# Decoder layer with top-k indexed attention, SiLU feed-forward and layer norms

A Trainium2 kernel in raw Bass, and a series of changes to it. Each change is traced through the code, then its result is given.

The kernel runs one decoder layer over 256 tokens, held as two tiles of 128 partitions. The sync queue streams weights into `raw` and `raw_in`. The scalar engine copies each piece to a high part, the vector engine (or Pool, for `MORE`) subtracts to get the low part, and the tensor engine sums three products of these parts in the PSUM banks of `acc`. Counting semaphores order the engines: `hi_done` and `lo_done` number the splits, `pe_used`, `acc_full` and `ffn_full` free buffers and announce sums, and `taken`, `res_done` and others report what has been read out. After the down projection the vector engine adds the residual into `xn` (into `acc` for token tile 1's last chunk) and gathers statistics. It then normalizes the rows, with part of token tile 1's shift formed by matmuls into `tp`, and the sync queue stores chunks as `y_done` rises.

## The inputs

The reference program's inputs, by name, type and shape:

~~~text
x: float32 [1, 256, 2048]
l0_w_in: float32 [2048, 848]
l0_q_norm: float32 [512]
l0_kv_norm: float32 [256]
l0_w_uq: float32 [512, 2048]
l0_w_qidx: float32 [512, 1024]
l0_w_uk: float32 [16, 128, 256]
l0_w_uv: float32 [16, 256, 128]
l0_w_out: float32 [2048, 2048]
l0_ln1_g: float32 [2048]
l0_ln1_b: float32 [2048]
l0_ffn_gate: float32 [2048, 5632]
l0_ffn_up: float32 [2048, 5632]
l0_ffn_down: float32 [5632, 2048]
l0_ln2_g: float32 [2048]
l0_ln2_b: float32 [2048]
l1_w_in: float32 [2048, 6160]
l1_w_gk_up: float32 [16, 1024]
l1_b_gk: float32 [1024]
l1_head_norm: float32 [512]
l1_w_out: float32 [2048, 2048]
l1_ln1_g: float32 [2048]
l1_ln1_b: float32 [2048]
l1_ffn_gate: float32 [2048, 5632]
l1_ffn_up: float32 [2048, 5632]
l1_ffn_down: float32 [5632, 2048]
l1_ln2_g: float32 [2048]
l1_ln2_b: float32 [2048]
~~~

## The kernel

This version passes the check below. Parts that the changes do not touch are left out, as marked.

~~~python
from contextlib import ExitStack
import numpy as np
import concourse.bass as bass
from concourse import mybir
F32 = mybir.dt.float32
F32R = mybir.dt.float32r
ACT = mybir.ActivationFunctionType
ALU = mybir.AluOpType
AX = mybir.AxisListType
P = 128
D = 2048
S = 256
TOK = S // P
KD = D // P
Q_RANK = 512
KV_RANK = 256
IDX_DIM = 64
IDX_HEADS = 16
HEADS = 16
HD = 128
TOPK = min(256, S // 4)
FFN = 5632
KF = FFN // P
ALPHA = 2.0 ** 0.25
EPS = 1e-5
ATTN_SCALE = HD ** -0.5
IDX_SCALE = (IDX_HEADS ** -0.5) * (IDX_DIM ** -0.5)
W_IN = Q_RANK + KV_RANK + IDX_DIM + IDX_HEADS
KQ = Q_RANK // P
KV = KV_RANK // P
GH = 4
GROUPS = HEADS // GH
KEYS = S + P
MASKED = 1e30
NOT_CAUSAL = -3.0e38
TAKEN = -3.4e38
NOT_TAKEN = -3.2e38
RAW_ELEMS = 2048
HALF = RAW_ELEMS // 2
RING = 4
IN_COLS = S + W_IN
IN_SLOTS = 7
IN_RING = 3
IN_HELD = 6
IN_CUT = S + Q_RANK
TWO_PARTS = 4
IN_SPLITS = KD + TWO_PARTS
WARM = 5
TURN_AT = 2
TURN_OUT = (4, 5, 6, 7)
R_QIDX = IN_SPLITS // 2
R_GROUP = 12
R_OUT = R_GROUP + 2 * GROUPS
R_FFN = R_OUT + KD
R_DOWN = R_FFN + 2 * KF
POOL_NORM = HEADS - GH
EARLY = 6
TILE_AFTER = (6, 10)
PIECE_OF = {s: s + EARLY for s in range(4 * GROUPS - EARLY)}
MORE = range(2 * R_GROUP + 4, 2 * R_GROUP + 8)
SPLIT_OF = {s: 2 * R_GROUP + 10 + s for s in range(10)}
SPLIT_OF.update({13: 2 * R_OUT + 4, 15: 2 * R_OUT + 5, 17: 2 * R_OUT + 6, 18: 2 * R_OUT + 7})
RELU = 3
CHUNKS = D // 512
LAST_ORDER = (3, 0, 1, 2)
GC = 512
COL_GROUPS = D // GC
OUT_K = HALF // GC
OUT_HALVES = KD // OUT_K
DOWN_K = (2, 1) * 4 + (2, 2) * 8
DOWN_BLOCKS = len(DOWN_K) // 2
DOWN_K0 = tuple(sum(DOWN_K[:h]) for h in range(len(DOWN_K)))
HELD = len(DOWN_K) - 2 * RING
M_PIECE = (1, 1, 2, 2)
M_PER_GROUP = sum(M_PIECE)
M_GROUP = 4
M_OUT = M_GROUP + GROUPS * M_PER_GROUP
M_DOWN = M_OUT + COL_GROUPS
def first_bank(s):
    g, j = divmod(s, 4)
    return M_GROUP + M_PER_GROUP * g + sum(M_PIECE[:j])
FC = 2 * P
TILES = FFN // FC
TILE_HALVES = KD // 2
GU_EARLY = 5
T1_CHUNKS = (2, 3, 0, 1)
T1_HALVES = (4, 5, 6, 7, 0, 1, 2, 3)
USED_FFN = KD - 1 + (OUT_HALVES - 1) * COL_GROUPS
USED_DOWN = USED_FFN + 3 + (TILE_HALVES - 1) * (TILES - 1)
AFTER_IN = {R_QIDX: IN_SPLITS - 3, R_QIDX + 1: IN_SPLITS - 2, R_QIDX + 2: IN_SPLITS, R_QIDX + 3: IN_SPLITS}
def in_parts(k):
    if k < TWO_PARTS:
        return (2 * k, 0, IN_CUT), (2 * k + 1, IN_CUT, IN_COLS)
    return ((k + TWO_PARTS, 0, IN_COLS),)
def fills(r):
    return (r - R_QIDX) // RING + 1
def layer_kernel(nc, a):
    ctx = ExitStack()
    with ctx:
        def sb(name, shape, dt=F32):
            return ctx.enter_context(nc.sbuf_tensor(name, shape, dt))
        def sem(name):
            return ctx.enter_context(nc.semaphore(name))
# ... lines 104 to 110 left out
        xn = sb("xn", [P, TOK, D])
        ident = sb("ident", [P, P])
        diag = sb("diag", [P, P])
        sig = sb("sig", [P, TOK, FC])
        hid = sb("hid", [P, TOK, FC])
        turned = sb("turned", [P, 2, S])
        stats = sb("stats", [P, TOK, COL_GROUPS * 6])
        small = sb("small", [P, 28])
        def at(base):
            offset = [base]
            def place(name, shape, dt=F32):
                t = nc.alloc_sbuf_tensor_at(name, shape, dt, offset=offset[0])
                offset[0] += int(np.prod(shape[1:])) * 4
                return t
            return place
# ... lines 126 to 159 left out
        PROJ = Q_RANK + KV_RANK + 2 * IDX_DIM + IDX_HEADS
# ... lines 161 to 164 left out
        qidx_t = place("qidx_t", [P, IDX_HEADS * IDX_DIM // P, S])
        sq = place("sq", [P, Q_RANK])
        not_causal = place("not_causal", [P, KEYS])
        masked = place("masked", [P, P])
        rms_g = place("rms_g", [P, KQ + KV])
        ln1_rows = at(base_r + (KF * 2 * S - 2 * D) * 4)("ln1_rows", [P, 2, D])
        ln2_rows = at(base_a)("ln2_rows", [P, 2, D])
        ssq = small[:, 0:4]
        rms_v = small[:, 4:8]
        rstd4 = small[:, 8:12]
        rms_r = small[:, 24:28]
        mean_var = small[:, 12:16]
        ln_v = small[:, 16:18]
        ln_s = small[:, 18:20]
        ln_r = small[:, 20:22]
        table_in = sb("table_in", [P, 2])
        row_min = sb("row_min", [P, 2, TOK])
        row_sum = sb("row_sum", [P, 2, TOK])
        row_inv = sb("row_inv", [P, 2, TOK])
        acc = ctx.enter_context(nc.psum_tensor("acc", [P, 4, 512], F32))
        tp = ctx.enter_context(nc.psum_tensor("tp", [P, 4, 512], F32))
        raw_full = [sem(f"raw_full{i}") for i in range(RING)]
        in_first = sem("in_first")
        in_full = [sem(f"in_full{i}") for i in range(IN_SLOTS)]
        warm_set = sem("warm_set")
        table_set = sem("table_set")
        rms_full = sem("rms_full")
        xn_full = sem("xn_full")
        ln1_rows_full = sem("ln1_rows_full")
# ... lines 194 to 230 left out
        pv_full = sem("pv_full")
        o_hi = sem("o_hi")
        o_lo = sem("o_lo")
        res_done = sem("res_done")
        stat_done = sem("stat_done")
        aggr_done = sem("aggr_done")
        var_done = sem("var_done")
        sqrt_done = sem("sqrt_done")
        diag_done = sem("diag_done")
        shift_full = sem("shift_full")
        y_gained = sem("y_gained")
        rstd_done = sem("rstd_done")
        x1_scaled = sem("x1_scaled")
        x1_done = sem("x1_done")
        xt_full = sem("xt_full")
        xt_hi = sem("xt_hi")
        xt_lo = sem("xt_lo")
# ... lines 248 to 260 left out
        def flat(name):
            return a[name].rearrange("n p e -> (n p) e")
        w_out_rows, w_gu_rows, w_down_rows = flat("w_out"), flat("w_gu"), flat("w_down")
        def used_out(g, h):
            n = OUT_HALVES - 1
            return (pe_used, KD - 1 + n * g + h + 1) if h < n else (acc_full, M_OUT + g + 1)
        def used_ffn(i, h):
            n = TILE_HALVES - 1
            return (pe_used, USED_FFN + 3 + n * (i - 1) + h + 1) if h < n else (ffn_full, i + 1)
        def hid_of(i, x):
            tile = hid_flat[:, bass.ds(i * 4 * S, 4 * S)].rearrange("p (c x s) -> p c x s", c=2, x=2)
            return tile[:, :, x, :]
        def used_down(g, h):
            n = len(DOWN_K) - 1
            return (pe_used, USED_DOWN + n * g + h + 1) if h < n else (acc_full, M_DOWN + g + 1)
        def split_place(v):
            return (more_hi, more_lo) if v in MORE else (w_hi, w_lo)
        def before_split(v):
            if v < 2 * R_QIDX + RING or v in MORE:
                return None
            return used_static(v - RING if v - RING not in MORE else v - 2 * RING)
        values = (v_a[:, 0, :, :], v_a[:, 1, :, :], v_b)
        def used_static(v):
            if v < 2 * R_GROUP:
                return acc_full, v - 2 * R_QIDX + 1
            if v < 2 * R_OUT:
                return acc_full, first_bank(v - 2 * R_GROUP + 1)
            return used_out(*divmod(v - 2 * R_OUT, OUT_HALVES))
        @block.sync
        def _(sp):
            def load(r, slot, dst_elems, src):
                sp.wait_ge(lo_done, AFTER_IN.get(r, 2 * r - 6) if isinstance(r, int) else 2 * r - 6)
                sp.dma_start(raw[:, slot, 0:dst_elems], src).then_inc(raw_full[slot], 16)
            sp.dma_start(raw_in[:, 0, 0:IN_CUT], a["x_w"][0][:, 0:IN_CUT]).then_inc(in_first, 16)
            sp.dma_start(raw_in[:, 0, IN_CUT:IN_COLS], a["x_w"][0][:, IN_CUT:IN_COLS]).then_inc(in_full[0], 16)
            for k in range(1, KD):
                if k >= IN_SLOTS:
                    sp.wait_ge(lo_done, in_parts(k - IN_SLOTS)[-1][0] + 1)
                sp.dma_start(raw_in[:, k % IN_SLOTS, :], a["x_w"][k]).then_inc(in_full[k % IN_SLOTS], 16)
            def rows(dst, first, full):
                for n in range(2):
                    row = a["ln_rows"][first + n:first + n + 1, :].broadcast_to([P, D])
                    sp.dma_start(dst[:, n, :], row).then_inc(full, 16)
            for n in range(2):
                load(R_QIDX + n, (R_QIDX + n) % RING, RAW_ELEMS, a["w_qidx"][n])
            for g in range(GROUPS):
                r = R_GROUP + 2 * g
                load(r, r % RING, RAW_ELEMS, a["w_uq"][g])
                load(r + 1, (r + 1) % RING, RAW_ELEMS, a["w_ukv"][g])
                if g == 0:
                    sp.dma_start(xn[:], a["x"].rearrange("(t p) d -> p t d", p=P)).then_inc(xn_full, 16)
            with sp.Fori(0, COL_GROUPS) as g:
                for j in range(RING):
                    load(R_OUT + RING * g + j, j, RAW_ELEMS,
                         w_out_rows[bass.ds(g * P, P), j * RAW_ELEMS:(j + 1) * RAW_ELEMS])
            sp.wait_ge(pv_full, HEADS)
            rows(ln1_rows, 0, ln1_rows_full)
            with sp.Fori(0, TILES) as i:
                for j in range(RING):
                    load(R_FFN + RING * i + j, j, RAW_ELEMS,
                         w_gu_rows[bass.ds(i * P, P), j * RAW_ELEMS:(j + 1) * RAW_ELEMS])
            def load_down(g, b):
                k0, k1 = DOWN_K0[2 * b], DOWN_K0[2 * b] + DOWN_K[2 * b] + DOWN_K[2 * b + 1]
                load(R_DOWN + DOWN_BLOCKS * g + b, b % RING, (k1 - k0) * GC,
                     w_down_rows[bass.ds(g * P, P), k0 * GC:k1 * GC])
            for b in range(RING):
                load_down(0, b)
            sp.wait_ge(ffn_full, TILES)
            rows(ln2_rows, 2, ln2_rows_full)
            for b in range(RING, DOWN_BLOCKS):
                load_down(0, b)
            with sp.Fori(1, COL_GROUPS) as g:
                for b in range(DOWN_BLOCKS):
                    load_down(g, b)
            def store(t, c):
                sp.dma_start(a["out"][t * P:(t + 1) * P, c * 512:(c + 1) * 512],
                             xn[:, t, c * 512:(c + 1) * 512]).then_inc(out_done, 16)
            for t in range(TOK):
                for n, c in enumerate(range(CHUNKS) if t == 0 else LAST_ORDER):
                    sp.wait_ge(y_done, CHUNKS * t + n + 1)
                    store(t, c)
            sp.wait_ge(out_done, 16 * 8)
        @block.scalar
        def _(act):
            def load_table(func):
                act.activation(table_in[:, 1:2], table_in[:, 0:1], func)
            act.wait_ge(table_set, 1)
            load_table(ACT.Sqrt)
            def hi_in(k):
                slot = k % IN_SLOTS
                for v, c0, c1 in in_parts(k):
                    if v == 0:
                        act.wait_ge(in_first, 16)
                    else:
                        act.wait_ge(in_full[slot], 16 * (k // IN_SLOTS + 1))
                    if k < KD - IN_HELD:
                        if k >= IN_RING:
                            act.wait_ge(pe_used, k - IN_RING + 1)
                        dst = in_hi[:, k % IN_RING, c0:c1]
                    else:
                        dst = held_hi[:, k - KD + IN_HELD, c0:c1]
                    act.activation(dst, raw_in[:, slot, c0:c1], ACT.Copy).then_inc(hi_done, 1)
            def hi_static(v):
                r, half = divmod(v, 2)
                if half == 0:
                    act.wait_ge(raw_full[r % RING], 16 * fills(r))
                if before_split(v) is not None:
                    act.wait_ge(*before_split(v))
                act.activation(split_place(v)[0][:, v % RING, :], raw[:, r % RING, half * HALF:(half + 1) * HALF],
                               ACT.Copy).then_inc(hi_done, 1)
            def take(m, dst):
                act.wait_ge(acc_full, m + 1)
                src = acc[:, m % 4, :]
                if len(dst.shape) == 3:
                    src = src.rearrange("p (n s) -> p n s", s=S)
                act.activation(dst, src, ACT.Copy).then_inc(taken, 1)
            def take_qidx(m):
                take(m, qidx_t[:, 2 * m:2 * m + 2, :])
# ... lines 379 to 393 left out
            def square(n, src, width):
                if n > 0:
                    act.wait_ge(ssq_done, n)
                act.activation(sq[:, 0:width], src, ACT.Square,
                               accum_out=ssq[:, n:n + 1]).then_inc(ssq_done, 1)
            c_kv, c_idx = Q_RANK, Q_RANK + KV_RANK
            c_end = c_idx + 2 * IDX_DIM + IDX_HEADS
            def take_kv(t):
                act.wait_ge(in_kv_full, t + 1)
                act.activation(proj[:, t, c_kv:c_idx + IDX_DIM], acc[:, 2 * t + 1, 0:KV_RANK + IDX_DIM],
                               ACT.Copy).then_inc(proj_done, 1)
                act.activation(proj[:, t, c_idx + IDX_DIM:c_end], acc[:, 2 * t + 1, KV_RANK:W_IN - Q_RANK],
                               ACT.Copy).then_inc(proj_done, 1)
                act.wait_ge(proj_done, 2 * t + 1)
                square(TOK + t, proj[:, t, c_kv:c_idx], KV_RANK)
# ... lines 409 to 418 left out
            def c_hi_step(n):
                act.wait_ge(proj_t, n + 1)
                dst = cq_t[:, n, 0, :] if n < KQ else ckv_t[:, n - KQ, 0, :]
                act.activation(dst, tp[:, n % 4, (n // 4) * S:(n // 4 + 1) * S], ACT.Copy,
                               scale=rms_g[:, n:n + 1]).then_inc(c_hi, 1)
# ... lines 424 to 461 left out
            for s in range(HEADS + 4):
# ... lines 463 to 477 left out
                if s in SPLIT_OF:
                    hi_static(SPLIT_OF[s])
            def hi_loop(used, raw_count, half, slot, n=HALF, first=None):
                first = half * n if first is None else first
                if half == 0:
                    act.wait_ge(raw_full[slot], 16 * raw_count)
                act.wait_ge(*used)
                act.activation(w_hi[:, (2 * slot + half) % RING, 0:n], raw[:, slot, first:first + n],
                               ACT.Copy).then_inc(hi_done, 1)
            def out_half(h, g):
                hi_loop(used_out(g, h - 4) if h >= 4 else used_out(g - 1, h + 4), fills(R_OUT + h // 2) + g,
                        h % 2, h // 2)
# ... lines 490 to 492 left out
            def hi_static_to(dst, used, r, half):
                if half == 0:
                    act.wait_ge(raw_full[r % RING], 16 * fills(r))
                if used is not None:
                    act.wait_ge(*used)
                act.activation(dst, raw[:, r % RING, half * HALF:(half + 1) * HALF], ACT.Copy).then_inc(hi_done, 1)
            for h in range(OUT_HALVES):
                r = R_OUT + RING * (COL_GROUPS - 1) + h // 2
                if h < RING:
                    hi_static_to(out_hi[:, h, :], None, r, h % 2)
                else:
                    hi_static_to(w_hi[:, h - RING, :], used_out(COL_GROUPS - 2, h), r, h % 2)
            for j in range(GU_EARLY):
                hi_static_to(gu_hi[:, j, :], None, R_FFN + j // 2, j % 2)
            def sqrt_step(t, n):
                act.wait_ge(var_done, n)
                act.activation(ln_s[:, t:t + 1], ln_v[:, t:t + 1], ACT.Sqrt).then_inc(sqrt_done, 1)
            def turned_hi(t, n):
                c = T1_CHUNKS[n] if t == 1 else n
                act.wait_ge(xt_full, CHUNKS * t + n + 1)
                src = tp[:, c, :].rearrange("p (k s) -> p k s", s=P)
                act.activation(act_t[:, 4 * c:4 * c + 4, 0, t * P:(t + 1) * P], src, ACT.Copy).then_inc(xt_hi, 1)
            def late_hi(h):
                hi_static_to(w_hi[:, h % RING, :], used_out(COL_GROUPS - 1, h), R_FFN + h // 2, h % 2)
            load_table(ACT.Sqrt)
            sqrt_step(0, 1)
            turned_hi(0, 0)
            turned_hi(0, 1)
            turned_hi(0, 2)
            late_hi(5)
            turned_hi(0, 3)
# ... lines 524 to 528 left out
            def silu_step(i, c):
                act.wait_ge(ffn_full, i + 1)
                act.activation(sig[:], acc[:, 2 * c:2 * c + 2, 0:FC], ACT.Silu).then_inc(ffn_sig, 1)
            def hid_hi(i):
                act.wait_ge(ffn_turned, i + 1)
                act.activation(hid_of(i, 0), turned[:], ACT.Copy).then_inc(ffn_hi, 1)
            def ffn_tile(i, c):
                for h in range(TILE_HALVES):
                    used = used_ffn(i - 1, h + RING) if h < RING else used_ffn(i, h - RING)
                    hi_loop(used, fills(R_FFN + h // 2) + i, h % 2, h // 2)
                    if h == 3:
                        silu_step(i - 1, 1 - c)
                    if h == 6:
                        hid_hi(i - 1)
# ... lines 543 to 546 left out
            def down_half(h, g):
                n = len(DOWN_K)
                used = used_down(g, h - 4) if h >= 4 else \
                    used_ffn(TILES - 1, h + 4) if isinstance(g, int) and g == 0 else used_down(g - 1, h + n - 4)
                hi_loop(used, fills(R_DOWN + h // 2) + DOWN_BLOCKS // RING * g, h % 2, h // 2 % RING,
                        n=DOWN_K[h] * GC, first=h % 2 * HALF)
# ... lines 553 to 555 left out
                    silu_step(TILES - 1, 1)
                if h == 6:
                    hid_hi(TILES - 1)
            with act.Fori(1, COL_GROUPS - 1) as g:
                for h in range(len(DOWN_K)):
                    down_half(h, g)
            for h in range(HELD + RING):
                down_half(h, COL_GROUPS - 1)
            for h in range(HELD + RING, len(DOWN_K)):
                if h % 2 == 0:
                    act.wait_ge(raw_full[h // 2 % RING],
                                16 * fills(R_DOWN + DOWN_BLOCKS * (COL_GROUPS - 1) + h // 2))
                act.activation(down_hi[:, h - HELD - RING, 0:DOWN_K[h] * GC],
                               raw[:, h // 2 % RING, h % 2 * HALF:h % 2 * HALF + DOWN_K[h] * GC],
                               ACT.Copy).then_inc(hi_done, 1)
            load_table(ACT.Sqrt)
            sqrt_step(0, 3)
            sqrt_step(1, 4)
        @block.vector
        def _(dve):
            dve.memset(sig[:], 0.0).then_inc(warm_set, 1)
            def lo_in(k):
                for v, c0, c1 in in_parts(k):
                    dve.wait_ge(hi_done, v + 1)
                    if k < KD - IN_HELD:
                        hi_, lo_ = in_hi[:, k % IN_RING, c0:c1], in_lo[:, k % IN_RING, c0:c1]
                    else:
                        n = k - KD + IN_HELD
                        hi_, lo_ = held_hi[:, n, c0:c1], held_lo[:, n, c0:c1]
                    dve.tensor_tensor(lo_, raw_in[:, k % IN_SLOTS, c0:c1], hi_, ALU.subtract).then_inc(lo_done, 1)
            def lo_static(v):
                r, half = divmod(v, 2)
                dve.wait_ge(hi_done, v + 1)
                dve.tensor_tensor(w_lo[:, v % RING, :], raw[:, r % RING, half * HALF:(half + 1) * HALF],
                                  w_hi[:, v % RING, :], ALU.subtract).then_inc(lo_done, 1)
            for k in range(KD):
                lo_in(k)
            for half in range(2):
                lo_static(2 * R_QIDX + half)
            def rms_chain(n, width):
                cols = slice(TOK * n, TOK * n + TOK)
                mean, root, inv = rstd4[:, cols], rms_v[:, cols], rms_r[:, cols]
                dve.wait_ge(ssq_done, TOK * n + TOK)
                dve.tensor_scalar(mean, ssq[:, cols], 1.0 / width, EPS, ALU.mult, ALU.add).then_inc(rms_var, 1)
                dve.wait_ge(rms_sqrt, n + 1)
                dve.reciprocal(inv, root).then_inc(rms_inv, 1)
# ... lines 602 to 610 left out
            def c_lo_step(n):
                dve.wait_ge(c_hi, n + 1)
                hi_, lo_ = (cq_t[:, n, 0, :], cq_t[:, n, 1, :]) if n < KQ else \
                    (ckv_t[:, n - KQ, 0, :], ckv_t[:, n - KQ, 1, :])
                dve.scalar_tensor_tensor(out=lo_, in0=tp[:, n % 4, (n // 4) * S:(n // 4 + 1) * S],
                                         scalar=rms_g[:, n:n + 1], in1=hi_, op0=ALU.mult,
                                         op1=ALU.subtract).then_inc(c_lo, 1)
# ... lines 618 to 697 left out
            def lo_loop(v, half, slot, n=HALF, first=None):
                first = half * n if first is None else first
                dve.wait_ge(hi_done, v + 1)
                h = (2 * slot + half) % RING
                dve.tensor_tensor(w_lo[:, h, 0:n], raw[:, slot, first:first + n], w_hi[:, h, 0:n],
                                  ALU.subtract).then_inc(lo_done, 1)
            def residual(g, t, m0, n0):
                part = xn[:, t, g * GC:(g + 1) * GC]
                if t == 0:
                    dve.wait_ge(acc_t0_full, m0 - M_OUT + g + 1)
                else:
                    dve.wait_ge(acc_full, m0 + g + 1)
                dve.scalar_tensor_tensor(out=part, in0=part, scalar=ALPHA, in1=acc[:, 2 * (g % 2) + t, :],
                                         op0=ALU.mult, op1=ALU.add).then_inc(res_done, 1)
                dve.wait_ge(res_done, n0 + TOK * g + t + 1)
                dve.bn_stats(stats[:, t, 6 * g:6 * g + 6], part).then_inc(stat_done, 1)
            def lo_to(dst, src_hi, v, slot, half, n=HALF):
                dve.wait_ge(hi_done, v + 1)
                dve.tensor_tensor(dst, raw[:, slot, half * HALF:half * HALF + n], src_hi,
                                  ALU.subtract).then_inc(lo_done, 1)
            dve.wait_ge(xn_full, 16)
            for g in range(COL_GROUPS):
# ... lines 720 to 730 left out
            dve.scalar_tensor_tensor(out=acc[:, 3, :], in0=xn[:, 1, 3 * GC:4 * GC], scalar=ALPHA, in1=acc[:, 3, :],
                                     op0=ALU.mult, op1=ALU.add).then_inc(res_done, 1)
            for j in range(GU_EARLY):
                lo_to(gu_lo[:, j, :], gu_hi[:, j, :], 2 * R_FFN + j, j // 2, j % 2)
            def row_var(t, n):
                dve.wait_ge(stat_done, TOK * COL_GROUPS * ((n + 1) // 2) - 1 + t)
                dve.bn_aggr(mean_var[:, 2 * t:2 * t + 2], stats[:, t, :]).then_inc(aggr_done, 1)
                dve.wait_ge(aggr_done, n)
                dve.tensor_scalar(ln_v[:, t:t + 1], mean_var[:, 2 * t + 1:2 * t + 2], EPS, None, ALU.add)\
                   .then_inc(var_done, 1)
            def row_rstd(t, n):
                dve.wait_ge(sqrt_done, n)
                dve.reciprocal(ln_r[:, t:t + 1], ln_s[:, t:t + 1]).then_inc(rstd_done, 1)
                dve.wait_ge(rstd_done, n)
            def row_stats(t, n):
                row_var(t, n)
                row_rstd(t, n)
            def centre(t, c, rows_, scaled):
                part = xn[:, t, c * 512:(c + 1) * 512]
                src = acc[:, 3, :] if (t, c) == (1, 3) else part
                dve.scalar_tensor_tensor(out=part, in0=src, scalar=mean_var[:, 2 * t:2 * t + 1],
                                         in1=rows_[:, 0, c * 512:(c + 1) * 512], op0=ALU.subtract,
                                         op1=ALU.mult).then_inc(scaled, 1)
            def shift(t, c, rows_, scaled, done, n=None):
                part = xn[:, t, c * 512:(c + 1) * 512]
                dve.wait_ge(scaled, CHUNKS * t + (c if n is None else n) + 1)
                dve.scalar_tensor_tensor(out=part, in0=part, scalar=ln_r[:, t:t + 1],
                                         in1=rows_[:, 1, c * 512:(c + 1) * 512], op0=ALU.mult,
                                         op1=ALU.add).then_inc(done, 1)
            def normalize(t, rows_, scaled, done):
                for c in range(CHUNKS):
                    centre(t, c, rows_, scaled)
                    if c > 0:
                        shift(t, c - 1, rows_, scaled, done)
                shift(t, CHUNKS - 1, rows_, scaled, done)
            def turned_lo(t, n):
                c = T1_CHUNKS[n] if t == 1 else n
                dve.wait_ge(xt_hi, CHUNKS * t + n + 1)
                dve.tensor_tensor(act_t[:, 4 * c:4 * c + 4, 1, t * P:(t + 1) * P],
                                  tp[:, c, :].rearrange("p (k s) -> p k s", s=P),
                                  act_t[:, 4 * c:4 * c + 4, 0, t * P:(t + 1) * P], ALU.subtract).then_inc(xt_lo, 1)
            def late_lo(h):
                lo_loop(2 * R_FFN + h, h % 2, h // 2)
            def last_residual(n_acc, n_res):
                part = xn[:, 0, 3 * GC:4 * GC]
                dve.wait_ge(acc_t0_full, n_acc)
                dve.scalar_tensor_tensor(out=part, in0=part, scalar=ALPHA, in1=acc[:, 2, :], op0=ALU.mult,
                                         op1=ALU.add).then_inc(res_done, 1)
                dve.wait_ge(res_done, n_res)
                dve.bn_stats(stats[:, 0, 18:24], part).then_inc(stat_done, 1)
# ... lines 781 to 788 left out
            def centre_1(n):
                centre(1, T1_CHUNKS[n], ln1_rows, x1_scaled)
            def shift_1(n):
                shift(1, T1_CHUNKS[n], ln1_rows, x1_scaled, x1_done, n)
# ... lines 793 to 809 left out
            def gate_up(i, c):
                dve.wait_ge(ffn_sig, i + 1)
                dve.tensor_tensor(hid[:], sig[:], acc[:, 2 * c:2 * c + 2, FC:2 * FC], ALU.mult).then_inc(ffn_hid, 1)
# ... lines 813 to 822 left out
            def hid_lo(i):
                dve.wait_ge(ffn_hi, i + 1)
                dve.tensor_tensor(hid_of(i, 1), turned[:], hid_of(i, 0), ALU.subtract).then_inc(ffn_lo, 1)
            def ffn_tile(i, c):
                for h in range(TILE_HALVES):
                    lo_loop(2 * R_FFN + TILE_HALVES * i + h, h % 2, h // 2)
                    if h == 3:
                        gate_up(i - 1, 1 - c)
                        turn_hid(i - 1, (0, 1))
                    if h == 4:
                        turn_hid(i - 1, (2, 3))
                    if h == 6:
                        hid_lo(i - 1)
# ... lines 836 to 850 left out
                    if g == 0 and h == 4:
                        turn_hid(TILES - 1, (2, 3))
                    if g == 0 and h == 6:
                        hid_lo(TILES - 1)
                    if g > 0 and h in (2, 4):
                        residual(g - 1, h // 2 - 1, M_DOWN, TOK * COL_GROUPS)
            dve.wait_ge(*used_down(COL_GROUPS - 1, HELD - 1))
            dve.scalar_tensor_tensor(out=acc[:, 3, :], in0=xn[:, 1, 3 * GC:4 * GC], scalar=ALPHA, in1=acc[:, 3, :],
                                     op0=ALU.mult, op1=ALU.add).then_inc(res_done, 1)
            dve.wait_ge(ln2_rows_full, 32)
            for c in range(CHUNKS - 1):
                part = xn[:, 1, c * 512:(c + 1) * 512]
                dve.tensor_tensor(part, part, ln2_rows[:, 0, c * 512:(c + 1) * 512], ALU.mult).then_inc(y_gained, 1)
            last_residual(M_DOWN - M_OUT + COL_GROUPS, 2 * TOK * COL_GROUPS)
            row_stats(0, 3)
            normalize(0, ln2_rows, y_scaled, y_done)
            dve.wait_ge(acc_full, M_DOWN + COL_GROUPS)
            dve.bn_stats(stats[:, 1, 18:24], acc[:, 3, :]).then_inc(stat_done, 1)
            row_stats(1, 4)
            dve.scalar_tensor_tensor(out=ln_s[:, 0:1], in0=mean_var[:, 2:3], scalar=-1.0, in1=ln_r[:, 1:2],
                                     op0=ALU.mult, op1=ALU.mult).then_inc(rstd_done, 1)
            dve.wait_ge(rstd_done, 5)
            dve.tensor_scalar(diag[:], ident[:], ln_s[:, 0:1], None, ALU.mult).then_inc(diag_done, 1)
            part = xn[:, 1, 3 * GC:4 * GC]
            dve.scalar_tensor_tensor(out=part, in0=acc[:, 3, :], scalar=mean_var[:, 2:3],
                                     in1=ln2_rows[:, 0, 3 * GC:4 * GC], op0=ALU.subtract,
                                     op1=ALU.mult).then_inc(y_scaled, 1)
            dve.wait_ge(y_scaled, CHUNKS + 1)
            dve.scalar_tensor_tensor(out=part, in0=part, scalar=ln_r[:, 1:2], in1=ln2_rows[:, 1, 3 * GC:4 * GC],
                                     op0=ALU.mult, op1=ALU.add).then_inc(y_done, 1)
            for c in range(CHUNKS - 1):
                part = xn[:, 1, c * 512:(c + 1) * 512]
                dve.wait_ge(shift_full, c + 1)
                dve.scalar_tensor_tensor(out=part, in0=part, scalar=ln_r[:, 1:2], in1=tp[:, c, :], op0=ALU.mult,
                                         op1=ALU.add).then_inc(y_done, 1)
        @block.gpsimd
        def _(pool):
            pool.memset(table_in[:], 1.0).then_inc(table_set, 1)
            pool.memset(ident[:], 0.0).then_inc(ident_done, 1)
            pool.wait_ge(ident_done, 1)
            pool.affine_select(out=ident[:], in_=ident[:], compare_op=ALU.not_equal, fill=1.0, base=0,
                               pattern=[[-1, P]], channel_multiplier=1).then_inc(ident_done, 1)
            pool.wait_ge(hi_done, IN_SPLITS - IN_HELD)
            pool.dma_start(rms_g[:], a["rms_g_t"]).then_inc(rms_full, 16)
            blocks = ((0, slice(0, P), P), (1, slice(P, KEYS), S))
            pool.memset(not_causal[:], 0.0).then_inc(mask_set, 1)
            pool.memset(masked[:], 0.0).then_inc(mask_set, 1)
            pool.wait_ge(mask_set, 2)
            for t, cols, n in blocks:
                half_set = pool.affine_select(out=not_causal[:, cols], in_=not_causal[:, cols],
                                              compare_op=ALU.is_ge, fill=NOT_CAUSAL, base=t * P,
                                              pattern=[[-1, n]], channel_multiplier=1)
            half_set.then_inc(mask_done, 1)
            pool.affine_select(out=masked[:], in_=masked[:], compare_op=ALU.is_ge, fill=MASKED, base=0,
                               pattern=[[-1, P]], channel_multiplier=1).then_inc(mask_done, 1)
            def lo_pool(v):
                pool.wait_ge(hi_done, v + 1)
                pool.wait_ge(lo_done, v)
                w = v % RING
                pool.tensor_tensor(more_lo[:, w, :], raw[:, v // 2 % RING, v % 2 * HALF:(v % 2 + 1) * HALF],
                                   more_hi[:, w, :], ALU.subtract).then_inc(lo_done, 1)
            pool.wait_ge(score_step, 2 * IDX_HEADS)
            for v in MORE:
                lo_pool(v)
            for s in range(POOL_NORM):
                pool.wait_ge(inv_done, s + 1)
                for t, cols, n in blocks:
                    pool.tensor_scalar(prob[:, s % 3, cols], prob[:, s % 3, cols],
                                       row_inv[:, (s + 1) % 2, t:t + 1], None, ALU.mult).then_inc(prob_done, 1)
        @block.tensor
        def _(pe):
            pe.wait_ge(warm_set, 1)
            for _ in range(WARM):
                pe.matmul(tp[:, 0, 0:S], sig[:, 0, 0:P], sig[:, 1, :], start=True, stop=True)
            def in_product(k, t, b):
                c0, c1 = ((S, IN_CUT), (IN_CUT, IN_COLS))[b]
                tok = slice(t * P, (t + 1) * P)
                if k < KD - IN_HELD:
                    hi_, lo_ = in_hi[:, k % IN_RING, :], in_lo[:, k % IN_RING, :]
                else:
                    hi_, lo_ = held_hi[:, k - KD + IN_HELD, :], held_lo[:, k - KD + IN_HELD, :]
                for x, w in ((hi_, hi_), (hi_, lo_), (lo_, hi_)):
                    last = pe.matmul(acc[:, 2 * t + b, 0:c1 - c0], x[:, tok], w[:, c0:c1],
                                     start=(k == 0 and x is hi_ and w is hi_), stop=(k == KD - 1 and x is lo_))
                return last
            def in_wait(k, part):
                parts = in_parts(k)
                if part < len(parts):
                    pe.wait_ge(lo_done, parts[part][0] + 1)
            first_held = KD - IN_HELD
            for k in range(first_held):
                for b in range(2):
                    in_wait(k, b)
                    for t in range(TOK):
                        last = in_product(k, t, b)
                last.then_inc(pe_used, 1)
            early = IN_HELD // 2
            for k in range(first_held, first_held + early):
                in_wait(k, 0)
                for t in range(TOK):
                    in_product(k, t, 0)
            for t in range(TOK):
                for k in range(first_held + early, KD):
                    if t == 0:
                        in_wait(k, 0)
                    last = in_product(k, t, 0)
                last.then_inc(in_q_full, 1)
            def turn(t, tiles):
                for n in tiles:
                    last = pe.transpose(tp[:, n % 4, (n // 4) * S + t * P:(n // 4) * S + (t + 1) * P],
                                        proj[:, t, n * P:(n + 1) * P], ident[:])
                    if t == TOK - 1:
                        last.then_inc(proj_t, 1)
# ... lines 964 to 966 left out
            for k in range(first_held, KD):
                if k == first_held + TURN_AT:
                    pe.wait_ge(ident_done, 2)
                    pe.wait_ge(proj_q0_done, 1)
                    pe.wait_ge(proj_q1_done, 1)
                    for t in range(TOK):
                        turn(t, range(KQ))
                last = in_product(k, 1, 1)
                last.then_inc(*((pe_used, 1) if k < KD - 1 else (in_kv_full, 1)))
            def tile_of(v, n, kts, act_tiles, m, half):
                hi_, lo_ = split_place(v)
# ... lines 978 to 1039 left out
            def product(bank0, t, lhs, k, parts, w, n, start, stop, resumed=False):
                for x, part in ((0, parts[0]), (0, parts[1]), (1, parts[0])):
                    last = pe.matmul(acc[:, bank0 + t, :], lhs[:, k, x, t * P:(t + 1) * P],
                                     part[:, w, n * GC:(n + 1) * GC],
                                     start=(start and x == 0 and part is parts[0]), stop=(stop and x == 1),
                                     skip_group_check=resumed)
                return last
            def wide(bank0, lhs, w, k_n, stop):
                def of(t, k, n):
                    return product(bank0, t, lhs, k, (w_hi, w_lo), w, n, k == 0, stop and (k, n) == k_n[-1])
# ... lines 1050 to 1115 left out
            def turn_in(t, n):
                c = T1_CHUNKS[n] if t == 1 else n
                pe.wait_ge(x1_done, CHUNKS * t + n + 1)
                if t == 1:
                    pe.wait_ge(xt_lo, c + 1)
                for b in range(4):
                    k = 4 * c + b
                    last = pe.transpose(tp[:, c, b * P:(b + 1) * P], xn[:, t, k * P:(k + 1) * P], ident[:])
                last.then_inc(xt_full, 1)
# ... lines 1125 to 1127 left out
                def half_of(t, h):
                    parts = (out_hi, out_lo) if h < RING else (w_hi, w_lo)
                    for n in range(OUT_K):
                        k = OUT_K * h + n
                        paused = t == 1 and h == 0 and n == OUT_K - 1
                        last = product(2 * (g % 2), t, o_t, k, parts, h % RING, n, k == 0, k == KD - 1 or paused,
                                       t == 1 and h > 0)
                    return last
# ... lines 1136 to 1187 left out
            def ffn_tile(i, c):
                if not (isinstance(i, int) and i == 1):
                    pe.wait_ge(ffn_hid, i - 1)
                for h in range(TILE_HALVES):
                    pe.wait_ge(lo_done, 2 * R_FFN + TILE_HALVES * i + h + 1)
                    for n in range(2):
                        for t in range(TOK):
                            last = product(2 * c, t, act_t, 2 * h + n, (w_hi, w_lo), h % RING, n,
                                           (h, n) == (0, 0), (h, n) == (TILE_HALVES - 1, 1))
                    last.then_inc(*((pe_used, 1) if h < TILE_HALVES - 1 else (ffn_full, 1)))
            first_tile()
            ffn_tile(1, 1)
# ... lines 1200 to 1202 left out
            def down_half(g, h, tokens):
                parts = (down_hi, down_lo) if g == COL_GROUPS - 1 and h >= HELD + RING else (w_hi, w_lo)
                for n in range(DOWN_K[h]):
                    k = DOWN_K0[h] + n
                    for t in tokens:
                        paused = g == COL_GROUPS - 1 and t == 1 and h == HELD - 1 and n == DOWN_K[h] - 1
                        last = product(2 * (g % 2), t, hid_t, k, parts, h % RING, n, k == 0,
                                       k == KF - 1 or paused, g == COL_GROUPS - 1 and t == 1 and h >= HELD)
                return last
            def down_group(g):
                both = range(TOK)
                pe.wait_ge(res_done, TOK * (COL_GROUPS - 1 + g))
                pe.wait_ge(ffn_hid, TILES - 1 + g % 2)
                held = HELD if g == COL_GROUPS - 1 else len(DOWN_K) - 1
                for h in range(held):
                    pe.wait_ge(lo_done, 2 * R_DOWN + len(DOWN_K) * g + h + 1)
                    if g == 0 and h == 0:
                        pe.wait_ge(ffn_lo, TILES - 1)
                    down_half(g, h, both).then_inc(pe_used, 1)
                for t in both:
                    if g == COL_GROUPS - 1 and t == 1:
                        pe.wait_ge(res_done, 2 * TOK * COL_GROUPS - 1)
                    for h in range(held, len(DOWN_K)):
                        if t == 0:
                            pe.wait_ge(lo_done, 2 * R_DOWN + len(DOWN_K) * g + h + 1)
                        if g == 0:
                            pe.wait_ge(ffn_lo, TILES)
                        last = down_half(g, h, (t,))
                    last.then_inc(*((acc_t0_full, 1) if t == 0 else (acc_full, 1)))
            for g in range(COL_GROUPS):
                down_group(g)
            pe.wait_ge(ln2_rows_full, 32)
            for c in range(CHUNKS - 1):
                pe.matmul(tp[:, c, :], ident[:], ln2_rows[:, 1, c * 512:(c + 1) * 512], start=True, stop=False)
            pe.wait_ge(diag_done, 1)
            for c in range(CHUNKS - 1):
                pe.matmul(tp[:, c, :], diag[:], ln2_rows[:, 0, c * 512:(c + 1) * 512], start=False,
                          stop=True).then_inc(shift_full, 1)
_OUT = ((1, S, D), "float32")
def kernel(**inputs):
# ... lines 1243 to 1245 left out
    def k_tiles(m, cols):
        k, n = m.shape
        return m.reshape(k // P, P, n // cols, cols).transpose(2, 1, 0, 3).reshape(n // cols, P, -1)
# ... lines 1249 to 1267 left out
    for name, value in arrays.items():
        value = np.ascontiguousarray(value)
        feed["in_" + name] = value
        aps[name] = nc.dram_tensor("in_" + name, value.shape, mybir.dt.from_np(value.dtype),
                                   kind="ExternalInput").ap()
    aps["out"] = nc.dram_tensor("out_0", (S, D), F32, kind="ExternalOutput").ap()
# ... lines 1274 to 1277 left out
~~~

## The check

Each version is built for the chip and then run in the instruction-level simulator with its race detector on. The run must end, and the outputs must be finite and agree with the reference within bounds. A version can fail by a data race (a PSUM bank conflict among them), a semaphore race, a deadlock, NaN or inf, wrong values, a read of memory that it has not written, or a refusal by the build. The simulator fills memory that was never written with NaN and refuses most reads of bytes that still belong to an earlier tile.

## Change 1, to the kernel above

~~~diff
--- before.py
+++ after.py
@@ -858,19 +858,21 @@
             dve.scalar_tensor_tensor(out=acc[:, 3, :], in0=xn[:, 1, 3 * GC:4 * GC], scalar=ALPHA, in1=acc[:, 3, :],
                                      op0=ALU.mult, op1=ALU.add).then_inc(res_done, 1)
             dve.wait_ge(ln2_rows_full, 32)
-            for c in range(CHUNKS - 1):
-                part = xn[:, 1, c * 512:(c + 1) * 512]
-                dve.tensor_tensor(part, part, ln2_rows[:, 0, c * 512:(c + 1) * 512], ALU.mult).then_inc(y_gained, 1)
+            def gain_into(c):
+                dve.tensor_tensor(acc[:, c, :], xn[:, 1, c * 512:(c + 1) * 512], ln2_rows[:, 0, c * 512:(c + 1) * 512],
+                                  ALU.mult).then_inc(y_gained, 1)
+            gain_into(0)
+            gain_into(1)
             last_residual(M_DOWN - M_OUT + COL_GROUPS, 2 * TOK * COL_GROUPS)
             row_stats(0, 3)
             normalize(0, ln2_rows, y_scaled, y_done)
+            gain_into(2)
             dve.wait_ge(acc_full, M_DOWN + COL_GROUPS)
             dve.bn_stats(stats[:, 1, 18:24], acc[:, 3, :]).then_inc(stat_done, 1)
-            row_stats(1, 4)
-            dve.scalar_tensor_tensor(out=ln_s[:, 0:1], in0=mean_var[:, 2:3], scalar=-1.0, in1=ln_r[:, 1:2],
-                                     op0=ALU.mult, op1=ALU.mult).then_inc(rstd_done, 1)
-            dve.wait_ge(rstd_done, 5)
-            dve.tensor_scalar(diag[:], ident[:], ln_s[:, 0:1], None, ALU.mult).then_inc(diag_done, 1)
+            row_var(1, 4)
+            dve.wait_ge(aggr_done, 4)
+            dve.tensor_scalar(diag[:], ident[:], mean_var[:, 2:3], -1.0, ALU.mult, ALU.mult).then_inc(diag_done, 1)
+            row_rstd(1, 4)
             part = xn[:, 1, 3 * GC:4 * GC]
             dve.scalar_tensor_tensor(out=part, in0=acc[:, 3, :], scalar=mean_var[:, 2:3],
                                      in1=ln2_rows[:, 0, 3 * GC:4 * GC], op0=ALU.subtract,
~~~

The change writes the gained chunks of token tile 1 into `acc` through `gain_into` and builds `diag` from the negated mean before the reciprocal. Two things are to be checked: whether the closing loop's `in0=part`, `ln_r` and `tp[:, c, :]` still combine into the normalized row, and whether each `acc` bank that `gain_into` writes is no longer needed by the residuals or by the matmuls.

In the kernel before the diff, `part` holds x times gain when the closing loop starts. `diag` carries minus mean times the reciprocal root r, so `tp[:, c, :]` is shift − mean · r · gain. The loop's `part * ln_r + tp` is then (x − mean) · r · gain + shift. The diff sends the gained product to `acc[:, c, :]`, so chunks 0 to 2 of `xn` keep plain x, and `diag` becomes minus mean alone. The loop still has `in0=part` and `scalar=ln_r[:, 1:2]`. It forms x · r + shift − mean · gain: the first term lacks the gain, the last lacks r.

Group 3 accumulates in banks `2 * (g % 2) + t`, that is 2 and 3. Banks 0 and 1 belong to group 2, whose `residual` calls waited on `acc_t0_full` and `acc_full` and stand ahead of `gain_into(0)`. `gain_into(2)` follows `last_residual`, which read bank 2 and waited on `res_done`. The banks are free, but the closing loop never takes its operand from them, and 1536 columns of tokens 128 to 255 are stored with wrong values.

Verdict: it gives wrong values.

Result: the version gave wrong values.

~~~text
output 0 (1, 256, 2048): relative error 3.947e-01 (under 2e-2 is asked for); farthest at (0, 199, 1281): -5.553145885467529 for -15.104463577270508
~~~

## Change 2, to the kernel above

This one passes the check and is taken as given; a later change starts from it.

~~~diff
--- before.py
+++ after.py
@@ -62,7 +62,7 @@
 SPLIT_OF.update({13: 2 * R_OUT + 4, 15: 2 * R_OUT + 5, 17: 2 * R_OUT + 6, 18: 2 * R_OUT + 7})
 RELU = 3
 CHUNKS = D // 512
-LAST_ORDER = (3, 0, 1, 2)
+LAST_PARTS = ((0, 0, 512), (1, 0, 512), (2, 0, 256), (2, 256, 512))
 GC = 512
 COL_GROUPS = D // GC
 OUT_K = HALF // GC
@@ -174,10 +174,10 @@
         rstd4 = small[:, 8:12]
         rms_r = small[:, 24:28]
         mean_var = small[:, 12:16]
-        ln_v = small[:, 16:18]
         ln_s = small[:, 18:20]
         ln_r = small[:, 20:22]
         table_in = sb("table_in", [P, 2])
+        eps = sb("eps", [P, 1])
         row_min = sb("row_min", [P, 2, TOK])
         row_sum = sb("row_sum", [P, 2, TOK])
         row_inv = sb("row_inv", [P, 2, TOK])
@@ -234,7 +234,7 @@
         res_done = sem("res_done")
         stat_done = sem("stat_done")
         aggr_done = sem("aggr_done")
-        var_done = sem("var_done")
+        eps_set = sem("eps_set")
         sqrt_done = sem("sqrt_done")
         diag_done = sem("diag_done")
         shift_full = sem("shift_full")
@@ -332,14 +332,16 @@
             with sp.Fori(1, COL_GROUPS) as g:
                 for b in range(DOWN_BLOCKS):
                     load_down(g, b)
-            def store(t, c):
-                sp.dma_start(a["out"][t * P:(t + 1) * P, c * 512:(c + 1) * 512],
-                             xn[:, t, c * 512:(c + 1) * 512]).then_inc(out_done, 16)
-            for t in range(TOK):
-                for n, c in enumerate(range(CHUNKS) if t == 0 else LAST_ORDER):
-                    sp.wait_ge(y_done, CHUNKS * t + n + 1)
-                    store(t, c)
-            sp.wait_ge(out_done, 16 * 8)
+            def store(n, t, c, c0=0, c1=512):
+                sp.wait_ge(y_done, n)
+                sp.dma_start(a["out"][t * P:(t + 1) * P, c * 512 + c0:c * 512 + c1],
+                             xn[:, t, c * 512 + c0:c * 512 + c1]).then_inc(out_done, 16)
+            for c in range(CHUNKS):
+                store(c + 1, 0, c)
+            store(CHUNKS + 1, 1, CHUNKS - 1)
+            for n, (c, c0, c1) in enumerate(LAST_PARTS):
+                store(CHUNKS + 2 + n, 1, c, c0, c1)
+            sp.wait_ge(out_done, 16 * (CHUNKS + 1 + len(LAST_PARTS)))
         @block.scalar
         def _(act):
             def load_table(func):
@@ -505,8 +507,9 @@
             for j in range(GU_EARLY):
                 hi_static_to(gu_hi[:, j, :], None, R_FFN + j // 2, j % 2)
             def sqrt_step(t, n):
-                act.wait_ge(var_done, n)
-                act.activation(ln_s[:, t:t + 1], ln_v[:, t:t + 1], ACT.Sqrt).then_inc(sqrt_done, 1)
+                act.wait_ge(aggr_done, n)
+                act.activation(ln_s[:, t:t + 1], mean_var[:, 2 * t + 1:2 * t + 2], ACT.Sqrt,
+                               bias=eps[:]).then_inc(sqrt_done, 1)
             def turned_hi(t, n):
                 c = T1_CHUNKS[n] if t == 1 else n
                 act.wait_ge(xt_full, CHUNKS * t + n + 1)
@@ -514,6 +517,7 @@
                 act.activation(act_t[:, 4 * c:4 * c + 4, 0, t * P:(t + 1) * P], src, ACT.Copy).then_inc(xt_hi, 1)
             def late_hi(h):
                 hi_static_to(w_hi[:, h % RING, :], used_out(COL_GROUPS - 1, h), R_FFN + h // 2, h % 2)
+            act.wait_ge(eps_set, 1)
             load_table(ACT.Sqrt)
             sqrt_step(0, 1)
             turned_hi(0, 0)
@@ -735,9 +739,6 @@
             def row_var(t, n):
                 dve.wait_ge(stat_done, TOK * COL_GROUPS * ((n + 1) // 2) - 1 + t)
                 dve.bn_aggr(mean_var[:, 2 * t:2 * t + 2], stats[:, t, :]).then_inc(aggr_done, 1)
-                dve.wait_ge(aggr_done, n)
-                dve.tensor_scalar(ln_v[:, t:t + 1], mean_var[:, 2 * t + 1:2 * t + 2], EPS, None, ALU.add)\
-                   .then_inc(var_done, 1)
             def row_rstd(t, n):
                 dve.wait_ge(sqrt_done, n)
                 dve.reciprocal(ln_r[:, t:t + 1], ln_s[:, t:t + 1]).then_inc(rstd_done, 1)
@@ -878,14 +879,15 @@
             dve.wait_ge(y_scaled, CHUNKS + 1)
             dve.scalar_tensor_tensor(out=part, in0=part, scalar=ln_r[:, 1:2], in1=ln2_rows[:, 1, 3 * GC:4 * GC],
                                      op0=ALU.mult, op1=ALU.add).then_inc(y_done, 1)
-            for c in range(CHUNKS - 1):
-                part = xn[:, 1, c * 512:(c + 1) * 512]
+            for c, c0, c1 in LAST_PARTS:
+                part = xn[:, 1, c * 512 + c0:c * 512 + c1]
                 dve.wait_ge(shift_full, c + 1)
-                dve.scalar_tensor_tensor(out=part, in0=part, scalar=ln_r[:, 1:2], in1=tp[:, c, :], op0=ALU.mult,
+                dve.scalar_tensor_tensor(out=part, in0=part, scalar=ln_r[:, 1:2], in1=tp[:, c, c0:c1], op0=ALU.mult,
                                          op1=ALU.add).then_inc(y_done, 1)
         @block.gpsimd
         def _(pool):
             pool.memset(table_in[:], 1.0).then_inc(table_set, 1)
+            pool.memset(eps[:], EPS).then_inc(eps_set, 1)
             pool.memset(ident[:], 0.0).then_inc(ident_done, 1)
             pool.wait_ge(ident_done, 1)
             pool.affine_select(out=ident[:], in_=ident[:], compare_op=ALU.not_equal, fill=1.0, base=0,
~~~

## Change 3, to the kernel above

This one passes the check and is taken as given; a later change starts from it.

~~~diff
--- before.py
+++ after.py
@@ -922,7 +922,7 @@
             pe.wait_ge(warm_set, 1)
             for _ in range(WARM):
                 pe.matmul(tp[:, 0, 0:S], sig[:, 0, 0:P], sig[:, 1, :], start=True, stop=True)
-            def in_product(k, t, b):
+            def in_product(k, t, b, which=("hh", "hl", "lh")):
                 c0, c1 = ((S, IN_CUT), (IN_CUT, IN_COLS))[b]
                 tok = slice(t * P, (t + 1) * P)
                 if k < KD - IN_HELD:
~~~

## Change 4, on top of change 3

~~~diff
--- before.py
+++ after.py
@@ -43,9 +43,11 @@
 IN_RING = 3
 IN_HELD = 6
 IN_CUT = S + Q_RANK
-TWO_PARTS = 4
-IN_SPLITS = KD + TWO_PARTS
-WARM = 5
+IN_EARLY = 2
+IN_CUTS = ((0, S, IN_CUT, IN_COLS), (0, IN_CUT, IN_COLS), (0, IN_CUT, IN_COLS))
+HIGH_FIRST = len(IN_CUTS)
+IN_SPLITS = KD + sum(len(c) - 2 for c in IN_CUTS)
+WARM = 4
 TURN_AT = 2
 TURN_OUT = (4, 5, 6, 7)
 R_QIDX = IN_SPLITS // 2
@@ -89,9 +91,9 @@
 USED_DOWN = USED_FFN + 3 + (TILE_HALVES - 1) * (TILES - 1)
 AFTER_IN = {R_QIDX: IN_SPLITS - 3, R_QIDX + 1: IN_SPLITS - 2, R_QIDX + 2: IN_SPLITS, R_QIDX + 3: IN_SPLITS}
 def in_parts(k):
-    if k < TWO_PARTS:
-        return (2 * k, 0, IN_CUT), (2 * k + 1, IN_CUT, IN_COLS)
-    return ((k + TWO_PARTS, 0, IN_COLS),)
+    first = k + sum(len(c) - 2 for c in IN_CUTS[:k])
+    cuts = IN_CUTS[k] if k < len(IN_CUTS) else (0, IN_COLS)
+    return tuple((first + n, cuts[n], cuts[n + 1]) for n in range(len(cuts) - 1))
 def fills(r):
     return (r - R_QIDX) // RING + 1
 def layer_kernel(nc, a):
@@ -184,7 +186,7 @@
         acc = ctx.enter_context(nc.psum_tensor("acc", [P, 4, 512], F32))
         tp = ctx.enter_context(nc.psum_tensor("tp", [P, 4, 512], F32))
         raw_full = [sem(f"raw_full{i}") for i in range(RING)]
-        in_first = sem("in_first")
+        in_first = [sem(f"in_first{i}") for i in range(IN_EARLY)]
         in_full = [sem(f"in_full{i}") for i in range(IN_SLOTS)]
         warm_set = sem("warm_set")
         table_set = sem("table_set")
@@ -291,9 +293,10 @@
             def load(r, slot, dst_elems, src):
                 sp.wait_ge(lo_done, AFTER_IN.get(r, 2 * r - 6) if isinstance(r, int) else 2 * r - 6)
                 sp.dma_start(raw[:, slot, 0:dst_elems], src).then_inc(raw_full[slot], 16)
-            sp.dma_start(raw_in[:, 0, 0:IN_CUT], a["x_w"][0][:, 0:IN_CUT]).then_inc(in_first, 16)
-            sp.dma_start(raw_in[:, 0, IN_CUT:IN_COLS], a["x_w"][0][:, IN_CUT:IN_COLS]).then_inc(in_full[0], 16)
-            for k in range(1, KD):
+            for k in range(IN_EARLY):
+                sp.dma_start(raw_in[:, k, 0:IN_CUT], a["x_w"][k][:, 0:IN_CUT]).then_inc(in_first[k], 16)
+                sp.dma_start(raw_in[:, k, IN_CUT:IN_COLS], a["x_w"][k][:, IN_CUT:IN_COLS]).then_inc(in_full[k], 16)
+            for k in range(IN_EARLY, KD):
                 if k >= IN_SLOTS:
                     sp.wait_ge(lo_done, in_parts(k - IN_SLOTS)[-1][0] + 1)
                 sp.dma_start(raw_in[:, k % IN_SLOTS, :], a["x_w"][k]).then_inc(in_full[k % IN_SLOTS], 16)
@@ -349,8 +352,8 @@
             def hi_in(k):
                 slot = k % IN_SLOTS
                 for v, c0, c1 in in_parts(k):
-                    if v == 0:
-                        act.wait_ge(in_first, 16)
+                    if k < IN_EARLY and c0 < IN_CUT:
+                        act.wait_ge(in_first[k], 16)
                     else:
                         act.wait_ge(in_full[slot], 16 * (k // IN_SLOTS + 1))
                     if k < KD - IN_HELD:
@@ -929,30 +932,42 @@
                     hi_, lo_ = in_hi[:, k % IN_RING, :], in_lo[:, k % IN_RING, :]
                 else:
                     hi_, lo_ = held_hi[:, k - KD + IN_HELD, :], held_lo[:, k - KD + IN_HELD, :]
-                for x, w in ((hi_, hi_), (hi_, lo_), (lo_, hi_)):
+                for x, w in [(hi_ if n[0] == "h" else lo_, hi_ if n[1] == "h" else lo_) for n in which]:
                     last = pe.matmul(acc[:, 2 * t + b, 0:c1 - c0], x[:, tok], w[:, c0:c1],
                                      start=(k == 0 and x is hi_ and w is hi_), stop=(k == KD - 1 and x is lo_))
                 return last
-            def in_wait(k, part):
+            def in_wait(k):
+                pe.wait_ge(lo_done, in_parts(k)[-1][0] + 1)
+            first_held = KD - IN_HELD
+            for k in range(HIGH_FIRST):
                 parts = in_parts(k)
-                if part < len(parts):
-                    pe.wait_ge(lo_done, parts[part][0] + 1)
-            first_held = KD - IN_HELD
-            for k in range(first_held):
                 for b in range(2):
-                    in_wait(k, b)
+                    columns = parts[len(parts) - 2 + b][0]
+                    pe.wait_ge(hi_done, columns + 1)
+                    for t in range(TOK):
+                        in_product(k, t, b, ("hh",))
+                    pe.wait_ge(lo_done, parts[0][0] + 1)
+                    for t in range(TOK):
+                        in_product(k, t, b, ("lh",))
+                    pe.wait_ge(lo_done, columns + 1)
+                    for t in range(TOK):
+                        last = in_product(k, t, b, ("hl",))
+                last.then_inc(pe_used, 1)
+            for k in range(HIGH_FIRST, first_held):
+                in_wait(k)
+                for b in range(2):
                     for t in range(TOK):
                         last = in_product(k, t, b)
                 last.then_inc(pe_used, 1)
             early = IN_HELD // 2
             for k in range(first_held, first_held + early):
-                in_wait(k, 0)
+                in_wait(k)
                 for t in range(TOK):
                     in_product(k, t, 0)
             for t in range(TOK):
                 for k in range(first_held + early, KD):
                     if t == 0:
-                        in_wait(k, 0)
+                        in_wait(k)
                     last = in_product(k, t, 0)
                 last.then_inc(in_q_full, 1)
             def turn(t, tiles):
~~~

The change recuts the first input tiles through `IN_CUTS`, loads two of them in two pieces each, and lets the tensor engine start on high parts before the low parts exist. Two things are to be checked: whether each `hi_done` and `lo_done` wait covers all columns of `in_hi` and `in_lo` that its products read, and whether `hi_in` waits on the `in_first` or `in_full` count that covers its columns.

`in_parts(0)` gives parts 0, 1, 2 with columns 0:256, 256:768, 768:1104. Tiles 1 and 2 give parts 3, 4 and 5, 6, cut at 768. Later tiles are one part, k + 4, so `IN_SPLITS` stays 20. For tile 0, b = 0, `columns` is 1: `hi_done` at 2 covers tokens and weights for "hh", `lo_done` at 1 covers low tokens for "lh", and `lo_done` at 2 covers low weights for "hl". With b = 1, `columns` is 2 and the counts are 3, 1, 3. Tiles 1 and 2 follow with 3, 4 and 5, 6. "hh" comes first, so `start` opens each of the four banks. The Trainium skill's TensorE page has matmuls complete in program order, so `pe_used` on the last "hl" releases the whole tile.

In `hi_in`, tiles 0 and 1 with `c0 < IN_CUT` wait on `in_first[k]`, whose DMA carries 0:768. The parts from 768 wait on `in_full[k]` at 16, raised by the second DMA. Tile 2 waits on its whole load. Tiles 7 and 8 add the second 16 in slots 0 and 1, matching the awaited 32.

Verdict: it passes the check.

Result: the version passed the check.

## Change 5, on top of change 2

~~~diff
--- before.py
+++ after.py
@@ -114,7 +114,7 @@
         sig = sb("sig", [P, TOK, FC])
         hid = sb("hid", [P, TOK, FC])
         turned = sb("turned", [P, 2, S])
-        stats = sb("stats", [P, TOK, COL_GROUPS * 6])
+        stats = sb("stats", [P, TOK, (COL_GROUPS + 1) * 6])
         small = sb("small", [P, 28])
         def at(base):
             offset = [base]
~~~

The change widens `stats` by six columns per token tile and leaves the code that uses it as it was. Two things are to be checked: whether every column of `stats[:, t, :]` that `bn_aggr` reads has been written by a `bn_stats`, and whether the larger tensor still fits beside the buffers that `at` places at fixed offsets.

`stats` becomes `[P, TOK, 30]`, since `(COL_GROUPS + 1) * 6` is 30. `residual` writes `stats[:, t, 6 * g:6 * g + 6]` for g no higher than 3, and the separate calls for the last group write `18:24`. All the code that fills the tensor was built for 24 columns and is unchanged, so columns 24 to 29 of each token tile receive nothing. `row_var` reads `stats[:, t, :]`, a slice that follows the new shape and takes all 30.

Its wait does not help. For n = 1 and t = 0 it asks `stat_done` for 8 − 1 + 0 = 7, a count of finished `bn_stats` calls that the existing writes supply. The `bn_aggr` then starts with six of its 30 input columns unwritten, already in the first normalization.

The growth is 2 * 6 * 4 = 48 bytes per partition. The layout does not decide the matter, because wherever the neighbouring buffers lie the aggregate reads its own unwritten columns. It is a read of memory that was never written.

Verdict: it reads memory that it has not written, or goes out of bounds.

Result: the version read memory that it had not written, or went out of bounds.

~~~text
RuntimeError: Attempt to read data for sbuf tensor stats (id: 17) accessed memory that's partially uninitialized
~~~
